# A change to a kernel

A Trainium2 kernel in Tile. Each change is traced through the code before it is run; then its result is given, and at the end why.

## The inputs

From the reference program:

~~~python
D_MODEL = 1024
BATCH = 1
SEQ = 2048
DEPTH = 1
HEAD_DIM = 64
D_MIX = D_MODEL
D_CONV = D_MIX // 2
D_ATTN = D_MIX - D_CONV
N_HEADS = D_ATTN // HEAD_DIM
CONV_WIDTH = 3
DILATED_BRANCHES = ((128, 1), (512, 4), (2048, 16))
BLOCK = 128
D_FF = ((-(-8 * D_MODEL // 3) + 255) // 256) * 256
D_IN = 3 * D_CONV + 3 * D_ATTN
EPS = 1e-6
kernel_name = "hybrid_shortconv_dilated_swa_swiglu"
_drawn_inputs = setup_inputs
def setup_inputs(seed: int = 0) -> dict:
    key = jax.random.key(seed)
    ks = jax.random.split(key, 13)
    f32 = jnp.float32
    def gain(k_, n):
        return 1.0 + 0.05 * jax.random.normal(k_, (DEPTH, n), f32)
    return {
        "x": jax.random.normal(ks[0], (BATCH, SEQ, D_MODEL), f32),
        "g_mix": gain(ks[1], D_MODEL),
        "w_in": jax.random.normal(ks[2], (DEPTH, D_MODEL, D_IN), f32) * D_MODEL ** -0.5,
        "conv_w": jax.random.normal(ks[3], (DEPTH, CONV_WIDTH, D_CONV), f32) * CONV_WIDTH ** -0.5,
        "g_q": gain(ks[4], HEAD_DIM),
        "g_k": gain(ks[5], HEAD_DIM),
        "g_conv_out": gain(ks[6], D_CONV),
        "g_attn_out": gain(ks[7], D_ATTN),
        "w_out": jax.random.normal(ks[8], (DEPTH, D_MIX, D_MODEL), f32) * D_MIX ** -0.5,
        "g_ffn": gain(ks[9], D_MODEL),
        "w_gate": jax.random.normal(ks[10], (DEPTH, D_MODEL, D_FF), f32) * D_MODEL ** -0.5,
        "w_up": jax.random.normal(ks[11], (DEPTH, D_MODEL, D_FF), f32) * D_MODEL ** -0.5,
        "w_down": jax.random.normal(ks[12], (DEPTH, D_FF, D_MODEL), f32) * D_FF ** -0.5,
    }
def setup_inputs(seed=0):
    import zlib
    import numpy as np
    out = dict(_drawn_inputs(seed))
    spreads = {}
    factors = {}
    for name, (base, spread) in spreads.items():
        noise = np.random.default_rng([zlib.crc32(name.encode()), seed]).standard_normal(out[name].shape)
        drawn = base * np.exp(spread * noise) if base else spread * noise
        out[name] = __import__('jax').numpy.asarray(drawn.astype(out[name].dtype))
    for name, factor in factors.items():
        out[name] = (out[name] * factor).astype(out[name].dtype)
    return out
~~~

## The kernel

This version passes the check below. Parts that the changes do not touch are left out, as marked.

~~~python
from contextlib import ExitStack, nullcontext
from itertools import chain, islice
import math
import concourse.bass as bass
import concourse.tile as tile
from concourse import mybir
from concourse.masks import make_identity
F32 = mybir.dt.float32
F16 = mybir.dt.float16
I32 = mybir.dt.int32
AF = mybir.ActivationFunctionType
ALU = mybir.AluOpType
AX = mybir.AxisListType
PSUM = bass.MemoryType.PSUM
DRAM = bass.MemoryType.DRAM
P = 128
S = 2048
D = 1024
KC = D // P
NT = S // P
# ... lines 21 to 23 left out
HD = 64
EPS = 1e-6
class Builder:
# ... lines 27 to 87 left out
    def gains(self, pool, parts, tag, shift):
# ... lines 89 to 91 left out
        for ap in parts:
            n = ap.shape[0] // P
# ... lines 94 to 98 left out
    def weights(self, cols, ux, dst=None, raw=None):
        nc = self.nc
        C = sum(ap.shape[1] for ap in cols)
# ... lines 102 to 104 left out
        for ap in cols:
            n = ap.shape[1]
# ... lines 107 to 116 left out
        sg = self.wsm.tile([P, KC], F32, name="w_sg")
        nc.vector.tensor_scalar_mul(sg, self.g_in[0], s)
        for k in range(KC):
            nc.scalar.activation(wh[:, k], raw[:, k], AF.Copy, scale=sg[:, k:k + 1])
            nc.vector.scalar_tensor_tensor(wl[:, k], raw[:, k], sg[:, k:k + 1], wh[:, k], op0=ALU.mult, op1=ALU.subtract)
# ... lines 122 to 127 left out
    def spill_pair(self, cols, ux, dst, un):
        nc = self.nc
        raws = []
        for ap in cols:
            raw = self.wraw.tile([P, KC, 256], F32, name="wraw")
            nc.sync.dma_start(raw, ap.rearrange("(c p) n -> p c n", p=P))
            raws.append(raw)
        s, u = self.pow2(self.wsm, self.vmax(*(r.rearrange("p k c -> p (k c)") for r in raws)), "w", 13, 13)
        nc.vector.tensor_tensor(un, u, ux, op=ALU.mult)
        sg = self.wsm.tile([P, 4], F32, name="w_sg")
        nc.vector.tensor_scalar(sg, self.g_out[0][:, 4:8], s, 2.0 ** -9, op0=ALU.mult, op1=ALU.mult)
        for i, raw in enumerate(raws):
            wh = self.wsp.tile([P, KC, 256], F16, name="wh")
            wl = self.wsp.tile([P, KC, 256], F16, name="wl")
            for k, f in [(slice(0, 4), s)] + [(4 + k, sg[:, k:k + 1]) for k in range(4)]:
# ... lines 143 to 150 left out
        mm = self.nc.tensor.matmul
        for k in ks:
            self.pe = mm(ps, lhsT=lh(k), rhs=rh(k), start=k == ks[0], stop=False)
            mm(ps, lhsT=lh(k), rhs=rl(k), start=False, stop=False)
            mm(ps, lhsT=ll(k), rhs=rh(k), start=False, stop=k == ks[-1])
            yield
    def transpose(self, out, in_):
        return self.nc.sync.dma_start_transpose(out=out, in_=in_)
    def run(self):
        tc, nc, A = self.tc, self.nc, self.A
        with ExitStack() as ctx:
            cp = ctx.enter_context(tc.tile_pool(name="const", bufs=1))
            self.cp = cp
            dr = self.dr = ctx.enter_context(tc.tile_pool(name="dram", bufs=1, space=DRAM))
            self.d_ya = dr.tile([P, 4, S], F32, name="d_ya")
            self.d_v = [dr.tile([2, S, 2 * HD + 2], F16, name=f"d_v{g}") for g in range(4)]
            self.d_u = [[dr.tile([S, self.W], F32, name=f"d_u{h}_{b}") for b in range(2)] for h in range(H)]
            self.d_wo = [dr.tile([P, 2, KC, 512], F16, name=f"d_wo{g}") for g in range(2)]
            self.d_y = dr.tile([S, 512], F32, name="d_y")
            self.d_x1 = dr.tile([S, D], F32, name="d_x1")
            self.d_h = dr.tile([S // 2, 7, 2 * 512], F16, name="d_h")
            self.d_wd = [dr.tile([P, NF // 2, 2, 512], F16, name=f"d_wd{n}") for n in range(7)]
            self.d_a = dr.tile([P, NF, S], F32, name="d_a")
# ... lines 174 to 180 stand in the diff
            self.wq = ctx.enter_context(tc.tile_pool(name="wq", bufs=2))
            with ExitStack() as c1:
                e = c1.enter_context
                self.psmm = e(tc.tile_pool(name="psmm", bufs=3, space=PSUM))
                self.qk = e(tc.tile_pool(name="qk", bufs=2))
                self.mixer(c1)
                self.fs = ctx.enter_context(tc.tile_pool(name="fs", bufs=1, side="right"))
                self.fw = ctx.enter_context(tc.tile_pool(name="fw", bufs=15, side="right"))
                self.gs = ctx.enter_context(tc.tile_pool(name="gs", bufs=2, side="right"))
                self.psg = ctx.enter_context(tc.tile_pool(name="psg", bufs=4, space=PSUM, side="right"))
                self.out_b()
            self.ffn()
        pass
    def setup(self):
        nc, A, cp = self.nc, self.A, self.cp
        self.g_in = self.gains(cp, [A["g_mix"][0]], "gin", 0)
        make_identity(nc, self.ident32)
        nc.vector.memset(self.ones, 1.0)
        for i, b in enumerate(self.SHIFTS):
            nc.vector.memset(self.eps[:, i:i + 1], 4.0 ** -b * EPS)
        nc.scalar.square(self.ones, self.ones)
        self.yamax = cp.tile([P, 16], F32, name="yamax")
        self.ssa = cp.tile([P, NT], F32, name="ssa")
        self.uq = cp.tile([P, 5], F32, name="uq")
        self.uo = self.uoa = cp.tile([P, 2], F32, name="uo")
        self.ga = cp.tile([P, 2, 4], F32, name="ga")
        self.rau = cp.tile([P, 2, NT], F32, name="rau")
        self.wc = cp.tile([P, 4, 3], F32, name="convw")
        for t in range(3):
            nc.scalar.dma_start(self.wc[:, :, t], A["conv_w"][0, t].rearrange("(c p) -> p c", p=P))
    def norm(self, i, xt, hl):
# ... lines 212 to 214 left out
        for j in range(n):
            nc.sync.dma_start(xt[j], self.A["x"][0][(i + j) * P:(i + j + 1) * P])
            nc.scalar.activation(hl[j][:, 0], xt[j], AF.Square, accum_out=ss[:, j:j + 1])
        r = self.rnorm(self.nxs, ss, n, D, f"nx{n}", self.XS)
        for j in range(n):
            h, l = hl[j][:, 0], hl[j][:, 1]
# ... lines 221 to 223 left out
            for q in range(2):
                self.sp = self.transpose(self.x[c][q][:, :, t], hl[j][:, q])
    def conv_steps(self, j, W, before=None, scratch=None):
# ... lines 227 to 234 left out
        for c in range(S // NC):
# ... lines 236 to 250 left out
            w1 = own[:, 0:2] if own is not None else pair(c, "qT").rearrange("p (a b) -> p a b", a=2)
# ... lines 252 to 262 left out
            else:
                nc.scalar.copy(cu[:, 0:2], prev[:, NC:NC + 2])
# ... lines 265 to 301 left out
    def conv_end(self, g):
        nc, cp = self.nc, self.cp
        o = slice(8 * g, 8 * g + 8)
        s, u = self.pow2(cp, self.vmax(self.yamax[:, o]), f"ya{g}", 13 - 9, 13 - 9)
        nc.vector.tensor_scalar_mul(self.ga[:, g], self.g_out[0][:, 0:4], s)
        v = cp.tile([P, 8], F32, name=f"cv_v{g}")
        nc.vector.tensor_scalar(v, self.ssa[:, o], 1.0 / 512, EPS, op0=ALU.mult, op1=ALU.add)
        r = self.rsqrt(cp, v, 8, f"cvr{g}")
        for m in range(2):
            nc.vector.tensor_scalar(self.rau[:, m, o], r, u, self.uoa[:, m:m + 1], op0=ALU.mult, op1=ALU.mult)
    def mixer(self, ctx):
# ... lines 313 to 316 left out
        with tc.tile_pool(name="keep", bufs=1) as self.keep:
            self.in_and_conv()
            self.attention()
    def in_and_conv(self):
        tc, nc, A = self.tc, self.nc, self.A
        w_in, w_out = A["w_in"][0], A["w_out"][0]
        self.d_wq = [self.dr.tile([P, 2, KC, 384], F16, name=f"d_wq{g}") for g in range(5)]
        with ExitStack() as c:
# ... lines 325 to 327 left out
            xp = self.xp = e(tc.tile_pool(name="nx", bufs=6))
# ... lines 329 to 334 left out
            ux = self.cp.tile([P, 1], F32, name="ux")
# ... lines 336 to 344 left out
            def norm(i, n):
                two = self.qk.tile([P, 2, D], F32, name="qT") if i <= 6 < i + n else None
# ... lines 347 to 350 left out
            for m in range(4):
                spills.append(lambda m=m: self.spill([w_in[:, o + m * P:o + (m + 1) * P] for o in (1536, 2048, 2560)], ux,
                                                     self.d_wq[m], self.uq[:, m:m + 1]))
            spills.append(lambda: self.spill(cols(3), ux, self.d_wq[4], self.uq[:, 4:5]))
            for m in range(2):
                spills.append(lambda m=m: self.spill_pair([w_out[:, 256 * q:256 * (q + 1)] for q in (2 * m, 2 * m + 1)],
                                                          self.g_out[1], self.d_wo[m], self.uo[:, m:m + 1]))
            for j in range(3):
# ... lines 359 to 372 left out
                if j == 1:
                    self.g_out = self.gains(self.cp, [A["g_conv_out"][0], A["g_attn_out"][0]], "gout", 9)
                n = -1
                for step in self.conv_steps(j, W, before):
# ... lines 377 to 379 left out
                    if j < 2 and n == (6, 2)[j]:
                        t1 = self.wq.tile([P, 2, KC, 384], F16, name="wq")
                        with tc.issue_after(self.dve.ins), tc.issue_after(self.sp.ins):
                            u1 = self.weights(cols(j + 1), ux, dst=(t1[:, 0], t1[:, 1]))[2]
                    elif n in ((9, 11), (5, 8, 11), (3, 8))[j]:
                        with tc.issue_after(self.sp.ins):
# ... lines 386 to 392 left out
    def attention(self):
        tc = self.tc
        with ExitStack() as c:
# ... lines 396 to 398 left out
            self.up = e(tc.tile_pool(name="up", bufs=1))
            self.at = e(tc.tile_pool(name="at", bufs=1))
            self.pools(e)
            self.attention_pairs()
    def attention_pairs(self):
# ... lines 404 to 427 left out
        sts = [dict() for _ in range(4)]
        for n, _ in enumerate(self.qkv_steps(0, sts[0])):
# ... lines 430 to 432 left out
        for g in range(4):
            a = self.attn_steps(g, sts[g])
            p = self.qkv_steps(g + 1, sts[g + 1]) if g < 3 else tail
# ... lines 436 to 439 left out
            for n, _ in enumerate(a):
                marks.append(self.pe_av.ins)
# ... lines 442 to 447 left out
    def tail_steps(self):
        nc, cp = self.nc, self.cp
# ... lines 450 to 476 left out
    def out_a(self, p):
# ... lines 478 to 484 left out
        xk = self.qk.tile([P, 2, D], F32, name="kb" if p % 2 else "qT")
# ... lines 486 to 492 left out
        for j in range(2):
# ... lines 494 to 506 left out
            self.x1[p].append(x1)
    def out_b(self):
        tc, nc, A = self.tc, self.nc, self.A
        with ExitStack() as c:
            e = c.enter_context
            op = self.op = e(tc.tile_pool(name="op", bufs=1))
            self.g_ffn = self.gains(self.cp, [A["g_ffn"][0]], "gffn", 0)
            self.u_ffn = self.cp.tile([P, 1], F32, name="u_ffn")
# ... lines 515 to 517 left out
            def prep(p):
# ... lines 519 to 521 left out
                for j in range(2):
                    tt = slice((p + 8 * j) * P, (p + 8 * j + 1) * P)
                    nc.sync.dma_start(yb[:, j, 0:512 - HD], self.d_y[tt, 0:512 - HD])
                ss = self.wsm.tile([P, 2, 2], F32, name="op_ss")
                hl = yh[:, p % 2]
# ... lines 527 to 529 left out
                for q, cs in enumerate((slice(0, cut), slice(cut, 512)) if p < 1 else (slice(0, 512),)):
                    for j in range(2):
                        nc.scalar.activation(hl[:, j, 0, cs], yb[:, j, cs], AF.Square, accum_out=ss[:, q, j:j + 1])
# ... lines 533 to 536 left out
                for j in range(2):
                    nc.scalar.activation(hl[:, j, 0], yb[:, j], AF.Copy, scale=r[:, j:j + 1])
                    nc.vector.scalar_tensor_tensor(hl[:, j, 1], yb[:, j], r[:, j:j + 1], hl[:, j, 0], op0=ALU.mult,
                                                   op1=ALU.subtract)
                    self.sp = self.transpose(mt[:, :, :, j].rearrange("p q k t -> p (q k) t"), hl[:, j].rearrange("p q c -> p (q c)"))
                return mt
            def tiles(p, mt):
# ... lines 544 to 547 left out
                for j in range(2):
# ... lines 549 to 558 left out
                    xs.append(xn)
# ... lines 560 to 568 left out
                for src, q, n in ((xs[0].rearrange("p (a b) -> p a b", a=2), 0, 2), (b22.unsqueeze(1), 2, 1),
                                  (t[:, 0:2], 3, 2), (t[:, 2:4], 5, 2)):
                    o = op.tile([P, n, 2, 512], F16, name=f"hl{q}", bufs=2 if n < 2 else 1)
                    nc.scalar.copy(o[:, :, 0], src)
# ... lines 573 to 577 left out
            for p in range(8):
                nx = prep(p + 1) if p < 7 else None
# ... lines 580 to 582 left out
                for n in {5: (0, 5), 6: (4, 1)}.get(p, ()):
                    with tc.issue_after(self.sp.ins):
                        self.ffn_load(self.big, n, 0, self.TAG[n])
                tiles(p, mt)
                mt = nx
                if p in (3, 5):
                    with tc.issue_after(self.dve.ins), tc.issue_after(self.act.ins), tc.issue_after(self.sp.ins):
                        self.Wn.append(self.left(A[("w_gate", "w_up")[len(self.Wn)]][0], 0))
# ... lines 591 to 598 left out
    def wsplit(self, x, s=None):
        w = self.fw.tile([P, 2, 4, P], F16, name="w")
        if s is None:
            self.nc.scalar.copy(w[:, 0], x)
# ... lines 603 to 607 left out
    def left(self, w, f):
# ... lines 609 to 616 left out
        sg = self.wsm.tile([P, KC], F32, name="w_sg")
        nc.vector.tensor_scalar_mul(sg, self.g_ffn[0], s)
        for k in range(KC):
            nc.scalar.activation(raw[:, k], raw[:, k], AF.Copy, scale=sg[:, k:k + 1])
# ... lines 621 to 655 left out
    def ffn(self):
# ... lines 657 to 659 left out
        with ExitStack() as c:
# ... lines 661 to 663 left out
            fp = e(tc.tile_pool(name="fd", bufs=1))
            amax = fp.tile([P, NP, 8], F32, name="amax")
            self.wpow = fp.tile([P, NP], F32, name="wpow")
            with ExitStack() as c2:
# ... lines 668 to 689 left out
                for f in range(NP):
                    W = Wn
                    for cc in range(2):
# ... lines 693 to 705 left out
                        sg = {}
                        def fin(x, ij, src):
                            if x == 0:
                                t = gp.tile([P, 512], F32, name="sg", bufs=4)
                                nc.scalar.activation(t, src, AF.Silu, scale=ug)
                                sg[ij] = t
                            else:
                                a = gp.tile([P, 512], F32, name="a", bufs=3)
                                nc.vector.scalar_tensor_tensor(a, src, uu, sg[ij], op0=ALU.mult, op1=ALU.mult)
# ... lines 715 to 718 left out
                        for x, (Wx, ps) in enumerate(((Wg, pg), (Wu, pu))):
# ... lines 720 to 725 left out
                            s1c = nc.scalar.copy(s1[x], ps[0])
# ... lines 727 to 742 left out
            with ExitStack() as c2:
# ... lines 744 to 746 left out
                sp = fp
# ... lines 748 to 750 left out
                def load_set(b):
                    f0, f1 = sets[b]
                    n_f = f1 - f0
                    m = sp.tile([P, 4], F32, name="am")
                    nc.vector.tensor_reduce(m[:, 0:n_f], amax[:, f0:f1], axis=AX.X, op=ALU.max)
                    nc.vector.tensor_tensor(m[:, 0:n_f], m[:, 0:n_f], self.wpow[:, f0:f1], op=ALU.mult)
                    s, u = self.pow2(sp, self.vmax(m[:, 0:n_f]), f"a{b}", 12, 24)
                    sf = sp.tile([P, 4], F32, name=f"asf{b}")
# ... lines 759 to 764 left out
                def fetch(b, p):
# ... lines 766 to 768 left out
                    for i in range(2):
                        for h in range(2):
                            self.sp = nc.sync.dma_start(raw[:, 0:n_f, 2 * i + h],
                                              self.d_a[:, f0 + NP * h:f1 + NP * h, (p + 8 * i) * P:(p + 8 * i + 1) * P])
                    return raw
                def prep(b, p, sf, raw):
# ... lines 775 to 783 left out
                    L = [None] * 7
                    for n in self.ORDER:
                        L[n] = self.fw.tile([P, 2, 4, P], F16, name="w")
                        nc.scalar.copy(L[n][:, 0, 0:n_f], src[n])
# ... lines 788 to 833 left out
                st = load_set(0)
                L = prep(0, 0, st[0], fetch(0, 0))
                second = fetch(0, 1)
                sp_ = self.sp
                for i in range(NT):
                    t = xp.tile([P, D], F32, name=f"x1_{i}")
                    x1.append(t)
# ... lines 841 to 844 left out
                for n, (b, p) in enumerate(work):
                    nx = []
                    def ahead():
                        if n + 1 < len(work):
                            b1, p1 = work[n + 1]
                            st1 = load_set(b1) if b1 != b else st
                            nx.extend((prep(b1, p1, st1[0], fetch(b1, p1) if n else second), st1))
                    if n:
                        ahead()
                    run(b, p, L, st[2], st[1], None if n else ahead)
                    if nx:
                        L, st = nx
class Fast(Builder):
    XS = 8
    RATE = 1.95
    def check(self):
        nc = self.nc
        nc.vector.tensor_single_scalar(self.dmin, self.dmin, 2.0 ** -6, op=ALU.is_lt)
        nc.vector.tensor_copy(self.low, self.vmax(self.dmin))
    def otherwise(self):
        rv = self.nc.values_load(self.low[0:1].bitcast(I32), min_val=0, max_val=0x3F800000,
                                 skip_runtime_bounds_check_because="it is 0.0 or 1.0")
        with self.tc.If(rv > 0):
            General(self.tc, self.A).run()
    def in_and_conv(self):
# ... lines 870 to 875 stand in the diff
            self.tmp = e(tc.tile_pool(name="tmp", bufs=3))
            self.cvx = e(tc.tile_pool(name="cvx", bufs=4, space=PSUM))
            self.pstr = e(tc.tile_pool(name="pstr", bufs=1, space=PSUM))
            early, norms = ExitStack(), ExitStack()
            self.cs = early.enter_context(tc.tile_pool(name="cs", bufs=2))
            xp = norms.enter_context(tc.tile_pool(name="nx", bufs=6, side="right"))
            self.nxs = norms.enter_context(tc.tile_pool(name="nxs", bufs=3, side="right"))
            self.setup()
            self.uoa = cp.tile([P, 2], F32, name="uoa")
            self.uc = cp.tile([P, 3], F32, name="uc")
            self.sv = cp.tile([P, 4], F32, name="sv")
            ux = self.ux = cp.tile([P, 1], F32, name="ux")
            nc.vector.tensor_scalar_mul(ux, self.g_in[1], 2.0 ** -self.XS)
            raw0 = self.wq.tile([P, 3, KC, P], F32, name="wq")
            t0 = self.wq.tile([P, 2, KC, 384], F16, name="wq")
            W = [None] * 3
            def first(m):
                cs = slice(m * P, (m + 1) * P)
                W[m] = self.weights([w_in[:, 512 * m:512 * m + P]], ux, dst=(t0[:, 0, :, cs], t0[:, 1, :, cs]),
                                    raw=raw0[:, m])
            def norm(i, n):
                two = self.qk.tile([P, 2, D], F32, name="qT") if i <= 6 < i + n else None
                self.norm(i, [two[:, k - 6] if k in (6, 7) else xp.tile([P, D], F32, name="nx_x") for k in range(i, i + n)],
# ... lines 899 to 914 left out
            for step in self.conv_steps(0, W, before):
# ... lines 916 to 918 left out
                if n == 6:
# ... lines 920 to 923 left out
                    with tc.issue_after(self.dve.ins), tc.issue_after(self.sp.ins):
# ... lines 925 to 930 left out
            for g in range(4):
                Wg = Wn
                for i in range(4):
                    with ExitStack() as behind:
# ... lines 935 to 938 left out
                        if (g, i) == (0, 2):
                            self.g_out = self.gains(cp, [A["g_conv_out"][0], A["g_attn_out"][0]], "gout", 9)
# ... lines 941 to 945 left out
    def operands(self, g):
# ... lines 947 to 956 left out
        sg = self.wsm.tile([P, KC], F32, name="w_sg")
        nc.vector.tensor_scalar_mul(sg, self.g_in[0], s)
        for k in range(KC):
            nc.scalar.activation(raw[:, k], raw[:, k], AF.Copy, scale=sg[:, k:k + 1])
# ... lines 961 to 963 left out
        def split(n, src):
            W[n] = self.ring.tile([P, 2, 4, 192], F16, name="w")
            hi, lo = (W[n][:, q].rearrange("p k (a d) -> p k a d", a=3) for q in range(2))
            nc.scalar.copy(hi, src)
# ... lines 968 to 971 left out
    def qk_constants(self):
        nc, A, kp = self.nc, self.A, self.keep
# ... lines 974 to 993 left out
    def project(self, g, c, W):
# ... lines 995 to 1033 left out
                      nc.vector.scalar_tensor_tensor(vl, fv, sv, vh, op0=ALU.mult, op1=ALU.subtract).ins]
        rows = slice(512 * c, 512 * (c + 1))
        for h in range(2):
            nc.sync.dma_start(self.d_v[g][h, rows].rearrange("(t p) c -> p t c", p=P),
                              vs[:, h].rearrange("p t x d -> p t (x d)"))
        ss, r, t = (fq.tile([P, 16], F32, name=nm) for nm in ("qk_ss", "qkr_y", "qkr_t"))
        nc.vector.tensor_reduce(ss, nv.rearrange("p x b d -> p (x b) d"), axis=AX.X, op=ALU.add)
        nc.scalar.activation(t, ss, AF.Ln, scale=1.0 / HD, bias=self.lnb[:, 0:1])
        nc.scalar.activation(r, t, AF.Exp, scale=-0.5, bias=self.lnb[:, 1:2])
        nc.vector.tensor_scalar(ss, ss, 1.0 / HD, EPS, op0=ALU.mult, op1=ALU.add)
        nc.vector.scalar_tensor_tensor(t, r, -0.5 * 2.0 ** -22, r, op0=ALU.mult, op1=ALU.mult)
        nc.vector.tensor_tensor(t, t, ss, op=ALU.mult)
        nc.vector.scalar_tensor_tensor(r, t, 1.5, r, op0=ALU.add, op1=ALU.mult)
        p = nc.gpsimd
        p.tensor_tensor(nv, fi[:, :, 0:128].rearrange("p x (b d) -> p x b d", b=2),
                        r.rearrange("p (x b) -> p x b", b=2).unsqueeze(3).broadcast_to([P, 8, 2, HD]), op=ALU.mult)
        nk = nv[:, :, 1]
        hl = self.qkhl
        self.marks.append(p.tensor_tensor(nk, nk, self.kgain.unsqueeze(1).broadcast_to([P, 8, HD]), op=ALU.mult).ins)
        for h in range(2):
            q, k = n[:, h, :, 0], n[:, h, :, 1]
            nc.scalar.copy(hl[:, :, h, 0], q)
            nc.scalar.copy(hl[:, :, 2 + h], k.unsqueeze(2).broadcast_to([P, 4, 2, HD]))
            p.tensor_tensor(hl[:, :, h, 1], q, hl[:, :, h, 0], op=ALU.subtract)
# ... lines 1058 to 1063 stand in the diff
        for m in range(3):
            o = 512 * m + (j + 1) * P
            nc.sync.dma_start(raw[:, :, m * P:(m + 1) * P], w_in[:, o:o + P].rearrange("(c p) n -> p c n", p=P))
        s, u = self.pow2(self.wsm, self.vmax(raw.rearrange("p k c -> p (k c)")), "w", 13, 13)
        nc.vector.tensor_tensor(self.uc[:, j:j + 1], u, self.ux, op=ALU.mult)
        sg = self.wsm.tile([P, KC], F32, name="w_sg")
        nc.vector.tensor_scalar_mul(sg, self.g_in[0], s)
        for k in range(KC):
            nc.scalar.activation(raw[:, k], raw[:, k], AF.Copy, scale=sg[:, k:k + 1])
        for m in range(3):
            w = self.tmp.tile([P, 2, KC, P], F16, name="t4")
            src = raw[:, :, m * P:(m + 1) * P]
            nc.scalar.copy(w[:, 0], src)
            nc.gpsimd.tensor_tensor(w[:, 1], src, w[:, 0], op=ALU.subtract)
            nc.sync.dma_start(self.d_wc[j][:, m], w)
    def spill_out(self, half, m):
        nc, w_out = self.nc, self.A["w_out"][0]
        raws = []
        for q in range(2):
            raw = self.tmp.tile([P, 4, 256], F32, name="t4")
            nc.sync.dma_start(raw, w_out[512 * half:512 * (half + 1), 512 * m + 256 * q:512 * m + 256 * (q + 1)]
                              .rearrange("(c p) n -> p c n", p=P))
            raws.append(raw)
        s, u = self.pow2(self.wsm, self.vmax(*(r.rearrange("p k c -> p (k c)") for r in raws)), "w", 13, 13)
        nc.vector.tensor_tensor((self.uoa, self.uo)[half][:, m:m + 1], u, self.g_out[1], op=ALU.mult)
        if half:
            sg = self.wsm.tile([P, 4], F32, name="w_sg")
            nc.vector.tensor_scalar(sg, self.g_out[0][:, 4:8], s, 2.0 ** -9, op0=ALU.mult, op1=ALU.mult)
            parts = [(k, sg[:, k:k + 1]) for k in range(4)]
        else:
            parts = [(slice(0, 4), s)]
        for q, raw in enumerate(raws):
# ... lines 1096 to 1098 left out
            nc.scalar.copy(w[:, 0], raw)
# ... lines 1100 to 1102 left out
    def conv_steps(self, j, W, before=None):
        nc, wc = self.nc, self.wc
        prev = late = None
        for c in range(4):
# ... lines 1107 to 1131 left out
            else:
                nc.scalar.copy(cu[:, 0:2], prev[:, 512:514])
            prev = cu
            nc.vector.scalar_tensor_tensor(cu[:, 2:514], ups, u, y, op0=ALU.mult, op1=ALU.mult)
            nc.scalar.activation(y, cu[:, 2:514], AF.Copy, scale=wc[:, j, 2:3])
            nc.vector.scalar_tensor_tensor(y, cu[:, 1:513], wc[:, j, 1:2], y, op0=ALU.mult, op1=ALU.add)
            nc.vector.scalar_tensor_tensor(y, cu[:, 0:512], wc[:, j, 0:1], y, op0=ALU.mult, op1=ALU.add)
            yield True
            gb, u = yield from gemm(1)
            self.dve = nc.vector.scalar_tensor_tensor(y, gb, u, y, op0=ALU.mult, op1=ALU.mult)
            nc.sync.dma_start(self.d_ya[:, j, t], y)
            at = c % 2 * 8 + 2 * j + c // 2
            nc.vector.tensor_reduce(self.yamax[:, at:at + 1], y, axis=AX.X, op=ALU.max,
                                    apply_absolute_value=True)
            s2 = self.sq[c] if j == 1 else self.cs.tile([P, 512], F32, name="c2", bufs=2)
            nc.scalar.activation(s2, y, AF.Square)
            if j > 1:
                nc.gpsimd.tensor_tensor(self.sq[c], self.sq[c], s2, op=ALU.add)
                s2 = self.sq[c]
            yield True
            late = s2 if j in (0, 3) else None
        self.last = late
    def load_pair(self, g, st):
        nc = self.nc
        for i, (nm, x) in enumerate((("qT", "qT"), ("ka", "ka"), ("kb", "kl"))):
            st[x] = self.qk.tile([P, 2, S], F16, name=nm, bufs=2)
# ... lines 1158 to 1169 stand in the diff
        t = self.vp.tile([P, NT, 2 * HD + 2], F16, name="v", bufs=2)
        if b == 1:
            for n in (0, 2):
                nc.sync.dma_start(t.rearrange("p (n r) c -> p n (r c)", n=4)[:, n:n + 2],
                                  dv.rearrange("(n p r) c -> p n (r c)", n=4, r=4)[:, n:n + 2])
        elif b == 2:
            nc.sync.dma_start(t.rearrange("p r c -> p (r c)"), dv.rearrange("(p r) c -> p (r c)", r=16))
        else:
            nc.sync.dma_start(t, dv.rearrange("(n p) c -> p n c", p=P))
        return t
    def attn_steps(self, g, st, nx):
        nc = self.nc
        uv = self.at.tile([P, 1], F32, name="uv")
        nc.vector.tensor_scalar_mul(uv, self.uq[:, g:g + 1], 2.0 ** 17)
# ... lines 1184 to 1196 stand in the diff
                ts = slice(c, c + n)
                bm = self.at.tile([P, NT], F32, name="bm", bufs=2)[:, 0:n]
                X = [r[:, ts] for r in (U[h, 0], R[h, 1], R[h, 2])]
# ... lines 1200 to 1206 stand in the diff
                nc.vector.tensor_scalar_mul(bm, bm, uv)
                y = self.y7[:, ts] if last else X[0][:, :, 0:HD]
# ... lines 1209 to 1215 stand in the diff
                    return q[:, u * P:(u + n) * P]
                if b == 1:
                    return q16.rearrange("p (x j) (n a) -> p j n x a", j=4, n=4)[:, u % 4, u // 4:u // 4 + n]
                return q16[:, u]
            def keys(u):
                o, d = ((u * P, 1), (u // 4 * 512 + u % 4, 4), (u, 16))[b]
                return [k[:, o:o + (P - 1) * d + 1:d] for k in (ka, kl)]
            step = 4 if b == 1 else 1
            if b == 1:
                tiles = [[4 * n + j for j in (j0, j0 + 1) for n in (n0, n0 + 1)] for n0 in (0, 2) for j0 in (0, 2)]
            else:
                tiles = [list(range(u0, u0 + 4)) for u0 in ((0, 8, 4, 12) if last and b == 0 else range(0, NT, 4))]
            for us in tiles:
                av = self.psav.tile([P, 4, HD + 1], F32, name="av")
                for pr in ((us,) if b == 2 else (us[0:2], us[2:4])):
                    if b == 2:
                        runs = [(u, u, 1) for u in pr]
                    else:
                        u, w = pr
                        runs = [(u, u, 2), (w, w, 1)]
                        if u >= step:
                            runs.insert(0, (u - step, u, 1))
                    at, o = {}, 0
                    sp = self.pss.tile([P, 512], F32, name="s")
                    for kb_, u, n in runs:
                        for i, k in enumerate(keys(kb_)):
                            nc.tensor.matmul(sp[:, o:o + n * P], lhsT=k, rhs=queries(u, n), start=i == 0, stop=i == 1)
# ... lines 1243 to 1255 stand in the diff
                    for u in pr:
                        ops = [(et[:, x, at[kb_, u]], Vb[:, kb_, c:c + HD + 1]) for x, c in ((0, 0), (0, HD + 1), (1, 0))
                               for kb_ in (u - step, u) if (kb_, u) in at]
                        for n_, (p_, v_) in enumerate(ops):
                            self.pe_av = nc.tensor.matmul(av[:, us.index(u)], lhsT=p_, rhs=v_, start=n_ == 0,
# ... lines 1261 to 1270 stand in the diff
                du = self.d_u[2 * g + h][b - 1]
                if b == 1:
                    for x in range(4):
                        nc.sync.dma_start(du.rearrange("(n a x r) c -> x a n (r c)", n=4, x=4, r=4)[x],
                                          Ub.rearrange("p (n r) c -> p n (r c)", n=4)[32 * x:32 * x + 32])
                else:
                    nc.sync.dma_start(du.rearrange("(p r) c -> p (r c)", r=16), Ub.rearrange("p r c -> p (r c)"))
# ... lines 1278 to 1284 stand in the diff
        self.psav = e(tc.tile_pool(name="psav", bufs=2, space=PSUM))
    def few(self):
# ... lines 1287 to 1303 stand in the diff
        nc.vector.tensor_scalar(self.bound, m, -HD ** 0.5, 15 * math.log(2.0), op0=ALU.mult, op1=ALU.add)
    def attention(self):
        with self.tc.tile_pool(name="q16", bufs=1) as self.q16:
            super().attention()
    def attention_pairs(self):
        nc, at = self.nc, self.at
        self.cs = at
        self.sq = [self.row[:, 0:512], self.row[:, 512:1024]] + [at.tile([P, 512], F32, name=f"sq{c}") for c in (2, 3)]
# ... lines 1312 to 1318 stand in the diff
                pass
        marks, done, lag = [], 0, 12
        n = 0
        for g in range(4):
            for _ in self.attn_steps(g, sts[g], sts[g + 1]):
                marks.append(self.pe_av.ins)
                with self.tc.issue_after(marks[n - lag]) if n >= lag else nullcontext():
                    while done < self.RATE * (n + 1):
                        next(fill, None)
                        done += 1
                n += 1
        for _ in fill:
            pass
    def fill(self):
        nc = self.nc
        def load(j):
            t = self.wq.tile([P, 3, 2, KC, P], F16, name="wq")
            nc.sync.dma_start(t, self.d_wc[j])
            return t
        t = load(0)
        for j in range(3):
            nx = load(j + 1) if j < 2 else None
            yield from self.conv_steps(j + 1, [(t[:, m, 0], t[:, m, 1], self.uc[:, j:j + 1])
                                               for m in range(3)])
            t = nx
        yield from self.tail_out()
class General(Builder):
    W = HD + 2
    RATES = (4.52, 3.49, 3.2, 2.1)
    def qkv_steps(self, g, st):
# ... lines 1349 to 1353 left out
        st["u"] = u
        yield
        qT = self.qk.tile([P, 2, 4, 4, P], F16, name="qT")
        ka, kl = (self.qk.tile([P, 4, 2, 512], F16, name=nm, bufs=2) for nm in ("ka", "kb"))
        dv = self.d_v[g]
        for i in range(0, NT, 4):
# ... lines 1360 to 1393 left out
            hl = self.qkhl
            for h in range(2):
                q, k = n4[:, :, h], n4[:, :, 2 + h]
                nc.scalar.copy(hl[:, h, :, 0], q)
                nc.scalar.copy(hl[:, 2 + h], k.unsqueeze(2).broadcast_to([P, 4, 2, HD]))
                nc.gpsimd.tensor_tensor(hl[:, h, :, 1], q, hl[:, h, :, 0], op=ALU.subtract)
                nc.gpsimd.tensor_tensor(hl[:, 4 + h, :, 0], k, hl[:, 2 + h, :, 0], op=ALU.subtract)
            for n_, dst in enumerate((qT.rearrange("p h j n t -> p (h j) n t")[:, :, i // 4],
                                      ka[:, i // 4].rearrange("p h (j t) -> p (h j) t", j=4),
                                      kl[:, i // 4].rearrange("p h (j t) -> p (h j) t", j=4))):
                self.transpose(dst, hl[:, 2 * n_:2 * n_ + 2].rearrange("p h j x d -> p (h j x d)"))
            yield
        st.update(qT=qT, ka=ka, kl=kl)
    def load_v(self, g, h, b):
        nc = self.nc
        dv = self.d_v[g][h]
        t = self.vp.tile([P, NT, 2 * HD + 2], F16, name="v", bufs=2)
# ... lines 1411 to 1415 left out
        else:
            for r in range(4):
                nc.sync.dma_start(t[32 * r:32 * r + 32], dv.rearrange("(n p r) c -> r p n c", n=NT, r=4)[r])
        return t
    def attn_steps(self, g, st):
        nc = self.nc
        uv = self.at.tile([P, 1], F32, name="uv")
        nc.vector.tensor_scalar_mul(uv, st["u"], 2.0 ** 20)
        V, U, R = {}, {}, {}
        for h, b in [(h, b) for h in range(2) for b in (1, 2, 0)]:
            qT = st["qT"][:, h]
            ka, kl = (st[x][:, :, h] for x in ("ka", "kl"))
            if b == 1:
                qn = self.at.tile([P, S], F16, name="qn", bufs=1)
                for n in range(4):
                    nc.gpsimd.tensor_copy(qn[:, n * 512:(n + 1) * 512].rearrange("p (t j) -> p t j", j=4),
                                          qT[:, :, n].rearrange("p j t -> p t j"))
            V[h, b] = self.load_v(g, h, b)
            last = g == 3 and h == 1
            def combine(c, n):
                ts = slice(c, c + n)
                bm = self.at.tile([P, NT], F32, name="bm", bufs=2)[:, 0:n]
                w = self.at.tile([P, 3, NT], F32, name="cw", bufs=2)[:, :, 0:n]
                X = [r[:, ts] for r in (U[h, 0], R[h, 1], R[h, 2])]
                nc.vector.tensor_tensor(bm, X[0][:, :, HD + 1], X[1][:, :, HD + 1], op=ALU.min)
                nc.vector.tensor_tensor(bm, bm, X[2][:, :, HD + 1], op=ALU.min)
                for q in range(3):
                    nc.vector.tensor_tensor(w[:, q], bm, X[q][:, :, HD + 1], op=ALU.subtract)
                nc.scalar.activation(w, w, AF.Exp)
                X = [x[:, :, 0:HD + 1] for x in X]
                e = nc.vector if last else nc.gpsimd
                for q in range(3):
                    e.tensor_tensor(X[q], X[q], w[:, q].unsqueeze(2).broadcast_to([P, n, HD + 1]), op=ALU.mult)
                e.tensor_tensor(X[1], X[1], X[2], op=ALU.add)
                e.tensor_tensor(X[0], X[0], X[1], op=ALU.add)
                nc.vector.reciprocal(bm, X[0][:, :, HD])
                nc.vector.tensor_scalar_mul(bm, bm, uv)
                y = self.y7[:, ts] if last else X[0][:, :, 0:HD]
                e.tensor_tensor(y, X[0][:, :, 0:HD], bm.unsqueeze(2).broadcast_to([P, n, HD]), op=ALU.mult)
                if not last:
                    i = (2 * g + h) * HD
                    nc.sync.dma_start(self.d_y.rearrange("(t p) c -> p t c", p=P)[:, :, i:i + HD], y)
            Ub = U[h, b] = self.up.tile([P, NT, HD + 2], F32, name="u", bufs=3)
            Vb = V[h, b]
            def query(u):
                if b == 0:
                    return qn[:, u * P:(u + 1) * P]
                if b == 1:
                    return qT[:, u % 4, u // 4]
                return qT[:, u % 4].rearrange("p n t -> p (n t)")[:, u // 4::4]
# ... lines 1466 to 1477 left out
            mask = self.masks[b == 0]
            def has_prev(u):
                return 1 if (b == 0 and u > 0) or (b == 1 and u >= 4) else 0
            for u0 in (0, 8, 4, 12) if last and b == 0 else range(0, NT, 4):
                av = self.psav.tile([P, 4, HD + 1], F32, name="av")
                four = not has_prev(u0 + 3)
                for us in (range(u0, u0 + 4),) if four else (range(u0, u0 + 2), range(u0 + 2, u0 + 4)):
                    blocks = [(u, x) for u in us for x in range(1 - has_prev(u), 2)]
                    nb = len(blocks)
                    at = {u: slice(P * blocks.index((u, 1 - has_prev(u))), P * blocks.index((u, 1)) + P) for u in us}
                    sp = self.pss.tile([P, 512], F32, name="s")
                    for u in us:
# ... lines 1490 to 1492 left out
                        for x in range(len(hi)):
                            o = sp[:, at[u].start + x * w:at[u].start + (x + 1) * w]
                            nc.tensor.matmul(o, lhsT=query(u), rhs=hi[x], start=True, stop=False)
                            nc.tensor.matmul(o, lhsT=query(u), rhs=lo[x], start=False, stop=True)
                    sm = self.ep.tile([P, 512], F32, name="sm", bufs=2) if four else sp
                    for u in us:
                        nc.vector.tensor_tensor_reduce(sm[:, at[u]], sp[:, at[u]], mask[:, P - P * has_prev(u):256],
                                                       accum_out=Ub[:, u, HD + 1:HD + 2], op0=ALU.add,
                                                       op1=ALU.min, scale=self.nkap, scalar=3e38)
                    et = self.ep.tile([P, 8, P], F16, name="et", bufs=4)[:, 0:2 * nb]
                    for u in us:
                        nc.scalar.activation(sm[:, at[u]], sm[:, at[u]], AF.Exp, scale=-1.0, bias=Ub[:, u, HD + 1:HD + 2])
                    w = nb * P
                    if four:
# ... lines 1507 to 1509 left out
                        nc.scalar.copy(et[:, 0:nb], pt)
                        nc.vector.tensor_tensor(et[:, nb:2 * nb], pt, et[:, 0:nb], op=ALU.subtract)
                    else:
                        eh = self.ep.tile([P, 8 * P], F16, name="eh", bufs=4)[:, 0:2 * w]
                        nc.scalar.copy(eh[:, 0:w], sm[:, 0:w])
                        nc.vector.tensor_tensor(eh[:, w:2 * w], sm[:, 0:w], eh[:, 0:w], op=ALU.subtract)
                        self.transpose(et, eh)
                    for u in us:
# ... lines 1518 to 1520 left out
                        for n_, (p_, v_) in enumerate(ops):
                            self.pe_av = nc.tensor.matmul(av[:, u - u0], lhsT=p_, rhs=v_, start=n_ == 0,
                                                          stop=n_ == len(ops) - 1)
                    yield
                nc.scalar.copy(Ub[:, u0:u0 + 4, 0:HD + 1], av)
                if last and b == 0:
                    combine(u0, 4)
            if b > 0:
                du = self.d_u[2 * g + h][b - 1]
                if b == 1:
                    nc.sync.dma_start(du.rearrange("(n p r) c -> p n (r c)", n=4, r=4),
                                      Ub.rearrange("p (n r) c -> p n (r c)", n=4))
                else:
                    nc.sync.dma_start(du.rearrange("(p r) c -> p (r c)", r=16), Ub.rearrange("p r c -> p (r c)"))
                t = R[h, b] = self.up.tile([P, NT, HD + 2], F32, name=f"r{b}")
                nc.sync.dma_start(t, du.rearrange("(b p) c -> p b c", p=P))
            elif not last:
                combine(0, NT)
    def pools(self, e):
        tc = self.tc
        self.pss = e(tc.tile_pool(name="pss", bufs=3, space=PSUM))
        self.pst = e(tc.tile_pool(name="pst", bufs=1, space=PSUM))
        self.psav = e(tc.tile_pool(name="psav", bufs=1, space=PSUM))
    def few(self):
        return self.pst.tile([P, 4, P], F32, name="pt")[:, 0, 0:4]
    def constants(self, m, u):
        nc = self.nc
        self.masks = []
        for name, pattern in (("mask", [[1, P]]), ("mask4", [[1, 4], [4, 32]])):
            mask = self.at.tile([P, 256], F32, name=name)
            nc.gpsimd.memset(mask, 0.0)
            for x, sg in ((0, 1), (1, -1)):
                m = mask[:, x * P:(x + 1) * P]
                if len(pattern) > 1:
                    m = m.rearrange("p (j t) -> p j t", j=4)
                nc.gpsimd.affine_select(m, m, pattern=[[sg * a, n] for a, n in pattern], compare_op=ALU.is_ge,
                                        fill=-1e30, base=0, channel_multiplier=-sg)
            self.masks.append(mask)
# ... lines 1559 to 1566 left out
def kernel(**inputs):
# ... lines 1568 to 1574 left out
    for name in _INS:
        a = _np.ascontiguousarray(inputs[name])
        arrays[f"in_{name}_dram"] = a
        args[name] = nc.dram_tensor(f"in_{name}_dram", a.shape, _mybir.dt.from_np(a.dtype), kind="ExternalInput").ap()
    out = nc.dram_tensor("out_0_dram", (1, S, D), F32, kind="ExternalOutput").ap()
# ... lines 1580 to 1584 left out
~~~

## The check

Each version is built for the chip and then run in the instruction-level simulator with its race detector on. The run must end, and the outputs must be finite and agree with the reference within bounds. A version can fail by a data race, a semaphore race, a deadlock, NaN or inf, wrong values, a read of memory that it has not written, or a refusal by the build. The simulator fills memory that was never written with NaN and refuses most reads of bytes that still belong to an earlier tile. Tile gives a tile its slot at its first write; tiles of one tag take their slots in the order in which the code first writes them, while other ready work may be reordered; a deadlock over slots is found when the kernel is built.

## Change 1, to the kernel above

~~~diff
--- before.py
+++ after.py
@@ -174,7 +174,7 @@
             self.ident32 = cp.tile([P, P], F32, name="ident32")
             self.ones = cp.tile([P, 1], F32, name="ones")
             self.eps = cp.tile([P, 3], F32, name="eps")
-            self.dmin = cp.tile([P, 11], F32, name="dmin")
+            self.dmin = cp.tile([P, 32], F32, name="dmin")
             self.low = cp.tile([P, 1], F32, name="low")
             self.wsm = ctx.enter_context(tc.tile_pool(name="wsm", bufs=3))
             self.big = ctx.enter_context(tc.tile_pool(name="big", bufs=1))
@@ -870,6 +870,7 @@
         tc, nc, A = self.tc, self.nc, self.A
         w_in, cp, dr = A["w_in"][0], self.cp, self.dr
         self.d_wc = [dr.tile([P, 3, 2, KC, P], F16, name=f"d_wc{j}") for j in range(3)]
+        self.d_q16 = [dr.tile([S, 2 * P], F16, name=f"d_q16{g}") for g in range(4)]
         self.d_qk = [dr.tile([S, 6 * P], F16, name=f"d_qk{g}") for g in range(4)]
         with ExitStack() as c:
             e = c.enter_context
@@ -1058,6 +1059,9 @@
             p.tensor_tensor(hl[:, :, 4 + h, 0], k, hl[:, :, 2 + h, 0], op=ALU.subtract)
         nc.sync.dma_start(self.d_qk[g][rows].rearrange("(j p) c -> p j c", p=P),
                           hl.rearrange("p j i x d -> p j (i x d)"))
+        for a in range(8):
+            nc.sync.dma_start(self.d_q16[g].rearrange("(r c j a) e -> c a r j e", r=NT, c=4, j=4)[c, a],
+                              hl[16 * a:16 * a + 16, :, 0:2].rearrange("p j i x d -> p j (i x d)"))
     def spill_conv(self, j):
         nc, w_in = self.nc, self.A["w_in"][0]
         raw = self.wq.tile([P, KC, 384], F32, name="wq")
@@ -1158,12 +1162,9 @@
             for c in range(4):
                 o = slice(512 * c, 512 * (c + 1))
                 self.transpose(st[x][:, :, o], self.d_qk[g][o, 256 * i:256 * (i + 1)])
-        st.setdefault("q16", [None, None])
-    def regroup(self, st, h):
-        t = st["q16"][h] = self.q16.tile([P, NT, P], F16, name="q16", bufs=2)
-        for n in range(4):
-            self.nc.gpsimd.tensor_copy(t[:, :, 32 * n:32 * n + 32],
-                                       st["qT"][:, h, 512 * n:512 * (n + 1)].rearrange("p (a r) -> p r a", r=NT))
+        st["q16"] = self.q16.tile([P, 2, NT, P], F16, name="q16", bufs=2)
+        for r in range(0, NT, 4):
+            self.transpose(st["q16"][:, :, r:r + 4].rearrange("p h r a -> p h (r a)"), self.d_q16[g][P * r:P * (r + 4)])
     def load_v(self, g, h, b):
         nc = self.nc
         dv = self.d_v[g][h]
@@ -1184,13 +1185,9 @@
         U, R = {}, {}
         for h, b in [(h, b) for h in range(2) for b in (1, 2, 0)]:
             q, ka, kl = (st[x][:, h] for x in ("qT", "ka", "kl"))
-            q16 = st["q16"][h]
-            if (h, b) == (0, 2):
-                self.regroup(st, 1)
+            q16 = st["q16"][:, h]
             if (h, b) == (1, 1) and g < 3:
                 self.load_pair(g + 1, nx)
-            if (h, b) == (1, 0) and g < 3:
-                self.regroup(nx, 0)
             Vb = self.load_v(g, h, b)
             last = g == 3 and h == 1
             def combine(c, n):
@@ -1200,7 +1197,7 @@
                 e = nc.vector if last else nc.gpsimd
                 e.tensor_tensor(X[1], X[1], X[2], op=ALU.add)
                 e.tensor_tensor(X[0], X[0], X[1], op=ALU.add)
-                d = 2 * g + h + c // 4
+                d = 2 * (2 * g + h) + c // n
                 nc.vector.tensor_reduce(self.dmin[:, d:d + 1], X[0][:, :, HD], axis=AX.X, op=ALU.min)
                 nc.vector.tensor_scalar_max(bm, X[0][:, :, HD], 2.0 ** -7)
                 nc.vector.reciprocal(bm, bm)
@@ -1209,7 +1206,7 @@
                 e.tensor_tensor(y, X[0][:, :, 0:HD], bm.unsqueeze(2).broadcast_to([P, n, HD]), op=ALU.mult)
                 if not last:
                     i = (2 * g + h) * HD
-                    nc.sync.dma_start(self.d_y.rearrange("(t p) c -> p t c", p=P)[:, :, i:i + HD], y)
+                    nc.sync.dma_start(self.d_y.rearrange("(t p) c -> p t c", p=P)[:, ts, i:i + HD], y)
             Ub = U[h, b] = self.up.tile([P, NT, HD + 1], F32, name="u", bufs=3)
             def queries(u, n):
                 if b == 0:
@@ -1243,13 +1240,17 @@
                         for x in range(n):
                             at[kb_, u + x * step] = slice(o + x * P, o + (x + 1) * P)
                         o += n * P
-                    if b < 2:
-                        nc.vector.tensor_tensor(sp[:, 0:o], sp[:, 0:o], self.masks[b][:, 512 - o:512], op=ALU.add)
                     e = self.ep.tile([P, 512], F32, name="sm", bufs=3)[:, 0:o]
                     nc.scalar.activation(e, sp[:, 0:o], AF.Exp, scale=self.kap, bias=self.bound)
-                    if b == 2:
-                        nc.gpsimd.affine_select(e, e, pattern=[[0, 4], [1, P]], compare_op=ALU.is_ge, fill=0.0, base=0,
-                                                channel_multiplier=-1)
+                    bl = e.rearrange("p (n c) -> p n c", c=P)
+                    d0 = o // P % 2
+                    for m, sg in ((bl, 1),) if b == 2 else ((bl[:, 1 - d0::2], 1), (bl[:, d0::2], -1)):
+                        pattern = [[0, m.shape[1]], [sg, P]]
+                        if b == 1:
+                            m = m.rearrange("p n (j t) -> p n j t", j=4)
+                            pattern[1:] = [[sg, 4], [4 * sg, 32]]
+                        nc.gpsimd.affine_select(m, m, pattern=pattern, compare_op=ALU.is_ge, fill=0.0, base=0,
+                                                channel_multiplier=-sg)
                     et = self.ep.tile([P, 2, 512], F16, name="et", bufs=4)[:, :, 0:o]
                     nc.scalar.copy(et[:, 0], e)
                     nc.vector.tensor_tensor(et[:, 1], e, et[:, 0], op=ALU.subtract)
@@ -1261,10 +1262,10 @@
                                                           stop=n_ == len(ops) - 1)
                     yield
                 if b == 1:
-                    nc.scalar.copy(Ub.rearrange("p (n r) c -> p r n c", n=4)[:, us[0] % 4:us[0] % 4 + 2, us[0] // 4:us[0] // 4 + 2],
-                                   av.rearrange("p (r n) c -> p r n c", r=2))
+                    nc.vector.tensor_copy(Ub.rearrange("p (n r) c -> p r n c", n=4)[:, us[0] % 4:us[0] % 4 + 2, us[0] // 4:us[0] // 4 + 2],
+                                          av.rearrange("p (r n) c -> p r n c", r=2))
                 else:
-                    nc.scalar.copy(Ub[:, us[0]:us[0] + 4], av)
+                    nc.vector.tensor_copy(Ub[:, us[0]:us[0] + 4], av)
                 if last and b == 0:
                     combine(us[0], 4)
             if b > 0:
@@ -1278,7 +1279,8 @@
                 t = R[h, b] = self.up.tile([P, NT, HD + 1], F32, name=f"r{b}")
                 nc.sync.dma_start(t, du.rearrange("(b p) c -> p b c", p=P))
             elif not last:
-                combine(0, NT)
+                combine(0, 8)
+                combine(8, 8)
     def pools(self, e):
         tc = self.tc
         self.pss = e(tc.tile_pool(name="pss", bufs=3, space=PSUM))
@@ -1287,17 +1289,6 @@
         return self.pss.tile([P, 512], F32, name="s")[:, 0:4]
     def constants(self, m, u):
         nc = self.nc
-        self.masks = []
-        for b in range(2):
-            mask = self.keep.tile([P, 512], F32, name=f"mask{b}")
-            nc.gpsimd.memset(mask, 0.0)
-            for x in range(4):
-                sg = 1 if x % 2 else -1
-                t = mask[:, x * P:(x + 1) * P].rearrange("p (x a) -> p x a", x=4)
-                pattern = [[32 * sg, 4], [sg, 32]] if b == 0 else [[sg, 4], [4 * sg, 32]]
-                nc.gpsimd.affine_select(t, t, pattern=pattern, compare_op=ALU.is_ge, fill=-1e30, base=0,
-                                        channel_multiplier=-sg)
-            self.masks.append(mask)
         self.kap = self.keep.tile([P, 1], F32, name="kap")
         nc.vector.tensor_scalar_mul(self.kap, u, HD ** -0.5 * 2.0 ** -22)
         self.bound = self.keep.tile([P, 1], F32, name="bound")
@@ -1312,7 +1303,6 @@
         self.y7 = self.row.rearrange("p (t d) -> p t d", d=HD)
         sts = [dict() for _ in range(5)]
         self.load_pair(0, sts[0])
-        self.regroup(sts[0], 0)
         fill = self.fill()
         with self.tc.issue_after(self.pe.ins):
             for _ in islice(fill, 24):
~~~

### Trace

1. The diff in order.
 - `dmin` grows from `[P, 11]` to `[P, 32]` in the const pool.
 - Four DRAM tiles `d_q16{g}` of `[2048, 256]` F16 are added.
 - `project` adds eight sync DMAs per `(g, c)` from `hl` into `d_q16[g]`.
 - `load_pair` allocates `q16` as `[P, 2, NT, P]`, bufs 2, filled by four transposes; `regroup` goes.
 - `attn_steps` takes `st["q16"][:, h]`; both `regroup` calls go.
 - `d` becomes `2 * (2 * g + h) + c // n`.
 - The `d_y` store selects `ts`.
 - The additive mask on `sp` gives way to `affine_select` on `e` after the exponential.
 - The copies of `av` into `Ub` move from ScalarE to VectorE.
 - `combine(0, NT)` becomes two calls of 8.
 - `masks` go from `constants`, and the first `regroup` goes.

2. `dmin` columns written. For heads other than the last, `n` is 8 and `c` is 0 or 8, so `c // n` is 0 or 1. First trip g=0, h=0 gives 0 and 1; middle trip g=2, h=0 gives 8 and 9; g=3, h=0 gives 12 and 13. The last head calls `combine(us[0], 4)` with `us[0]` = 0, 8, 4, 12, so `d` = 14, 16, 15, 17. The set is 0 to 17 with no collision, 18 columns. In the old code `2 * g + h + c // 4` gave 0 to 6 and then 7 to 10, exactly 11, matching the old width.

3. Who reads `dmin`? `check` does: `nc.vector.tensor_single_scalar(self.dmin, self.dmin, 2.0 ** -6, op=ALU.is_lt)` takes the whole tile, 32 columns. Columns 18 to 31, 14 floats per partition, need another writer. `setup` memsets only `ones` and `eps`, plus its gains and constants; the allocation in `run` has no memset; `constants` and `attention_pairs` write none. The old width fitted its writers exactly, so the old code needed no initial fill. No printed line writes columns 18 to 31 before `check`. The omitted lines cannot be examined for a fill, but the diff adds none. The read therefore covers bytes never written, on every schedule. A comparison with NaN would commonly give 0, which may hide the value from `low`; the read itself still happens.

4. Layout of `d_q16`. A source row is position `512c + 128j + p`, with `p = 16a + r`, hence `16 * (32c + 8j + a) + r`. The view `(r c j a)` with sizes 16, 4, 4, 8 puts it at row `128r + 32c + 8j + a`. First: c=0, a=0 writes rows 0, 8, 16, 24 for r=0. Middle: c=2, a=3, j=1, r=5 is position 1205 and row 640+64+8+3 = 715. Last: c=3, a=7, j=3, r=15 is position 2047 and row 2047. All 2048 rows are written once. Each side is `[16, 4, 256]`; the SBUF partition comes from dim 0 alone, starting at 16a, which satisfies what the Trainium skill says of SBUF access patterns on its SBUF page. Columns `hl[:, j, 0:2]` are the query hi and lo of both heads, the same 256 columns that `d_qk` slices for `qT`.

5. Transposes. `d_q16[g][P * r:P * (r + 4)]` is `[512, 256]`, and the destination is `[P, 2, 512]`: column `128h + p` lands at partition p, head h. The old `regroup` set `t[:, r, 32n + a]` from position `512n + 16a + r`; the new entry `[h, r, i]` holds position `16i + r`, equal for `i = 32n + a`. Dtype is two bytes, rows and columns are multiples of 16, and issue is from sync only, so these stay in the one transposing stream of SP. The projection's writes precede `load_pair(0)` in code, and `d_q16` is a Tile-managed tile, so the DRAM dependency carries a wait.

6. Could `q16` be replaced while read? Slots are 2. Pair 0 takes one, and pair 1 is loaded at (1, 1) of g=0 into the other. Pair 2 is loaded at (1, 1) of g=1 after all of pair 0's reads in code, so its release is reachable. `st["q16"]` exists before `attn_steps(g, ...)` reads it because `load_pair` runs for pair 0 before the loop and for the next pair inside the prior group.

7. Masks. With `o` = 512, `d0` = 0: blocks 1 and 3 get sg=1, 0 and 2 get -1, matching runs prev, own, prev, own. With `o` = 384, `d0` = 1: blocks 0 and 2 get 1, block 1 gets -1, matching own, prev, own. For b=0 the value is t; for b=1 it is `j + 4t`, as in the removed patterns. For b=2 the pattern is `[[0, 4], [1, P]]`, unchanged. `e` is SBUF, so GpSimd never touches PSUM. Zero after the exponential equals the former exponential of -1e30, and `bound` with its `-HD ** 0.5` term applies to unmasked scores as it already did for b=2. The split copies follow the selects in code and read `e`, so Tile orders them.

8. Halved `combine`. `X`, `bm` and `y` all have 8 blocks, and the store selects `ts` of the same length. `Ub` rows 0 to 15 are covered by slices 0:8 and 8:16. The VectorE copies read `av` in PSUM and write fp32 SBUF, one PSUM input each, which is legal.

9. Space. `q16` goes from 2 × 4096 to 2 × 8192 bytes per partition, +8192; two masks of 2048 bytes leave; the net is about +4 KiB plus `dmin`. The total cannot be formed from the printed pools.

10. The layout, mask, slot and reduction questions close. The one fault left is that `check` reads columns 18 to 31 of `dmin` with no printed writer, certain on every schedule. The uncertainty is an omitted fill, or the comparison absorbing the NaN without a complaint. The forecast is a read of unwritten memory.

Verdict before the run: it reads memory that it has not written, or goes out of bounds (chance of passing: 33 in 100).

### Result

The version read memory that it had not written, or went out of bounds.

~~~text
RuntimeError: Attempt to read data for sbuf tensor dmin_97 (id: 9) accessed memory that's partially uninitialized
~~~

## Trying a fix

Step 3 found this: `dmin_97` is the tile `dmin`, and its partially uninitialized part is columns 18 to 31, which `check` reads whole. A repair must match width to the 18 written columns; `[P, 18]` does so without a memset whose value must be neutral.

~~~diff
--- before.py
+++ after.py
@@ -175,5 +175,5 @@
             self.ones = cp.tile([P, 1], F32, name="ones")
             self.eps = cp.tile([P, 3], F32, name="eps")
-            self.dmin = cp.tile([P, 32], F32, name="dmin")
+            self.dmin = cp.tile([P, 18], F32, name="dmin")
             self.low = cp.tile([P, 1], F32, name="low")
             self.wsm = ctx.enter_context(tc.tile_pool(name="wsm", bufs=3))
~~~

Seven heads write columns 0 to 13 and the last head writes 14 to 17, so all 18 columns hold data before `check` reads them, as all 11 did before. The tile only shrinks, so space cannot get worse than in the version that built. What remains is a fault after `check` or a wrong value that the stopped run hid, such as in the regrouped queries or the masks; the trace found none. Chance of passing: 88 in 100.

The patched version passed the check.

The run confirms that at width 18 `check` no longer reads unwritten columns, and it showed no second fault that the check reports; the patched version was not run on a chip. The call of `check` stands in left-out lines, so that it comes after the last head's writes rests on the passing run, not on printed code. The patch cures the fault and gives up nothing of the change but the 14 spare columns. "A repair must match width" is too strong: a memset of a neutral value before the writes would serve too.

## Why change 1 failed

The rule that decides is the check's own: a VectorE read such as this one is refused when any of its bytes was never written. `check` applies `tensor_single_scalar` to the whole of `self.dmin`, so every column needs a writer. Before the change the index filled the tile's width exactly.

On a chip (not run) the 14 columns would hold leftover bytes. A leftover value below 2^-6 would set the flag that `otherwise` tests, but nothing in this kernel calls `otherwise`, so the `General` path would not run.

The trace in hindsight. The forecast was right, and step 3 decided it with its 14 columns that no printed line writes. Step 2's counts hold, for the new index and for the old.

Left-out lines could have held a fill; the result settles that none covered the tile. The doubt in step 10, that the comparison might absorb the NaN without a complaint, is settled too: the read itself was refused. Step 9 left the space total unformed; the patched version, with the same `q16` tiles, fits.

To carry over. When a change widens a tile or renumbers the columns written into it, list the columns written on every path to each read and compare them with the columns that the read covers.
